# A change to a kernel

A Trainium2 kernel in Tile. Each change is traced through the code before it is run; then its result is given, and at the end why.

## The inputs

From the reference program:

~~~python
D_MODEL = 1024
BATCH = 1
SEQ = 1024
DEPTH = 1
HEAD_DIM = 64
CONV_CH = 256
CONV_WIDTH = 31
N_Q_HEADS = 12
N_KV_HEADS = 4
Q_PER_KV = N_Q_HEADS // N_KV_HEADS
NSA_WIDTH = N_Q_HEADS * HEAD_DIM
MIX_WIDTH = CONV_CH + NSA_WIDTH
KV_WIDTH = N_KV_HEADS * HEAD_DIM
CMP_LEN = 32
CMP_STRIDE = 16
CMP_HIDDEN = 256
SEL_BLOCK = 64
SEL_TOPK = 8
WINDOW = 512
Q_BLOCK = 64
N_BRANCH = 3
FORCED_BONUS = 1000.0
D_FF = -(-8 * D_MODEL // (3 * 256)) * 256
IN_COLS = 2 * CONV_CH + NSA_WIDTH + 6 * KV_WIDTH + N_BRANCH * N_Q_HEADS
EPS = 1e-6
kernel_name = "hymba_conformer_nsa_alibi_trunk"
_drawn_inputs = setup_inputs
def setup_inputs(seed: int = 0) -> dict:
    key = jax.random.key(seed)
    ks = jax.random.split(key, 20)
    f32 = jnp.float32
    def nrm(k, shape, scale):
        return jax.random.normal(k, shape, f32) * scale
    return {
        "x": nrm(ks[0], (BATCH, SEQ, D_MODEL), 1.0),
        "attn_norm": 1.0 + nrm(ks[1], (DEPTH, D_MODEL), 0.05),
        "w_in": nrm(ks[2], (DEPTH, D_MODEL, IN_COLS), D_MODEL ** -0.5),
        "conv_w": nrm(ks[3], (DEPTH, CONV_WIDTH, CONV_CH), CONV_WIDTH ** -0.5),
        "conv_b": nrm(ks[4], (DEPTH, CONV_CH), 0.01),
        "conv_ln_g": 1.0 + nrm(ks[5], (DEPTH, CONV_CH), 0.05),
        "conv_ln_b": nrm(ks[6], (DEPTH, CONV_CH), 0.01),
        "cmp_k_pe": nrm(ks[7], (DEPTH, CMP_LEN, HEAD_DIM), 0.1),
        "cmp_k_w1": nrm(ks[8], (DEPTH, CMP_LEN, HEAD_DIM, CMP_HIDDEN), (CMP_LEN * HEAD_DIM) ** -0.5),
        "cmp_k_w2": nrm(ks[9], (DEPTH, CMP_HIDDEN, HEAD_DIM), CMP_HIDDEN ** -0.5),
        "cmp_v_pe": nrm(ks[10], (DEPTH, CMP_LEN, HEAD_DIM), 0.1),
        "cmp_v_w1": nrm(ks[11], (DEPTH, CMP_LEN, HEAD_DIM, CMP_HIDDEN), (CMP_LEN * HEAD_DIM) ** -0.5),
        "cmp_v_w2": nrm(ks[12], (DEPTH, CMP_HIDDEN, HEAD_DIM), CMP_HIDDEN ** -0.5),
        "w_out": nrm(ks[13], (DEPTH, MIX_WIDTH, D_MODEL), MIX_WIDTH ** -0.5),
        "ffn_norm": 1.0 + nrm(ks[14], (DEPTH, D_MODEL), 0.05),
        "w_gate_up": nrm(ks[15], (DEPTH, D_MODEL, 2 * D_FF), D_MODEL ** -0.5),
        "w_down": nrm(ks[16], (DEPTH, D_FF, D_MODEL), D_FF ** -0.5),
        "final_norm": 1.0 + nrm(ks[17], (D_MODEL,), 0.05),
    }
def setup_inputs(seed=0):
    import zlib
    import numpy as np
    out = dict(_drawn_inputs(seed))
    spreads = {}
    factors = {'conv_b': 8.0,
     'conv_ln_g': 2.922,
     'conv_ln_b': 21.595,
     'cmp_k_pe': 38.743,
     'cmp_v_pe': 2.899}
    for name, (base, spread) in spreads.items():
        noise = np.random.default_rng([zlib.crc32(name.encode()), seed]).standard_normal(out[name].shape)
        drawn = base * np.exp(spread * noise) if base else spread * noise
        out[name] = jnp.asarray(drawn.astype(out[name].dtype))
    for name, factor in factors.items():
        out[name] = (out[name] * factor).astype(out[name].dtype)
    return out
~~~

## The kernel

This version passes the check below. Parts that the changes do not touch are left out, as marked.

~~~python
import math
from contextlib import ExitStack
import numpy as np
import concourse.bass as bass
import concourse.tile as tile
from concourse import mybir
from concourse.masks import make_identity
from concourse._compat import with_exitstack
F32 = mybir.dt.float32
F32R = mybir.dt.float32r
AF = mybir.ActivationFunctionType
ALU = mybir.AluOpType
AX = mybir.AxisListType
PSUM = bass.MemoryType.PSUM
P = 128
T = 1024
DM = 1024
NT = T // P
KT = DM // P
CONV = 256
WIDTH = 31
HEADS = 12
GROUPS = 4
REP = HEADS // GROUPS
HD = 64
DFF = 2816
NF = DFF // P
EPS = 1e-6
SCALE = HD ** -0.5
BIG = 2.0 ** 96
BIG_C = 2.0 ** 104
CLAMP = 2.0 ** 90
FORCED = 1000.0
NEG = -1.0e30
C_Q = 2 * CONV
C_KC = C_Q + HEADS * HD
C_VC = C_KC + 256
C_KS = C_VC + 256
C_VS = C_KS + 256
C_KW = C_VS + 256
C_VW = C_KW + 256
C_G = C_VW + 256
WCH = 1096
def _slopes(n):
    def pow2(m):
        start = 2.0 ** (-8.0 / m)
        return [start ** (i + 1) for i in range(m)]
    c = 2 ** math.floor(math.log2(n))
    s = pow2(n) if c == n else pow2(c) + pow2(2 * c)[0::2][: n - c]
    return [float(v) for v in np.asarray(s, dtype=np.float32)]
SLOPES = _slopes(HEADS)
RATIO_B = 0.9
RATIO_C = 1.8
LEAD_C = 6.0
@with_exitstack
def tile_hymba(ctx: ExitStack, tc, x, attn_norm, w_in, conv_w, conv_b, conv_ln_g, conv_ln_b,
               cmp_k_pe, cmp_k_w1, cmp_k_w2, cmp_v_pe, cmp_v_w1, cmp_v_w2,
               w_out, ffn_norm, w_gate_up, w_down, final_norm, out):
    nc = tc.nc
    dve, act, pool, pe, sp = nc.vector, nc.scalar, nc.gpsimd, nc.tensor, nc.sync
    def open_pool(name, side):
        stack = ExitStack()
        return stack, stack.enter_context(tc.tile_pool(name=name, bufs=1, side=side, reuse_waits="tile"))
    cp = ctx.enter_context(tc.tile_pool(name="const", bufs=1, side="left"))
    wp = ctx.enter_context(tc.tile_pool(name="weights", bufs=3, side="left"))
    ps = ctx.enter_context(tc.tile_pool(name="psum", bufs=4, space=PSUM))
    BANKS = {"s": 2, "t": 2, "o": 2, "z": 2}
    def bank(name, tag="z"):
        return ps.tile([P, 512], F32, tag=tag, name=name, bufs=BANKS[tag])
    q_d = tc.dram_tile([2, HEADS * HD, T], F32, name="q_d")
    ks_d = tc.dram_tile([2, 256, T], F32, name="ks_d")
    kw_d = tc.dram_tile([2, 256, T], F32, name="kw_d")
    vs_d = tc.dram_tile([T, GROUPS, P], F32, name="vs_d")
    vw_d = tc.dram_tile([T, GROUPS, P], F32, name="vw_d")
    mix_d = tc.dram_tile([2, DM, T], F32, name="mix_d")
# ... lines 76 to 78 left out
    ident = cp.tile([P, P], F32, name="ident")
    make_identity(nc, ident)
    mhalf = cp.tile([P, 1], F32, name="mhalf")
    dve.memset(mhalf, -0.5)
    qsc = cp.tile([P, HEADS // 2], F32, name="qsc")
    for h in range(HEADS):
        pool.memset(qsc[(h % 2) * HD:(h % 2 + 1) * HD, h // 2:h // 2 + 1], -SCALE / SLOPES[h])
    gates = cp.tile([P, NT, 36], F32, name="gates")
    kch = cp.tile([P, 256], F32R, name="kch")
    kcl = cp.tile([P, 256], F32R, name="kcl")
    vcs = cp.tile([P, GROUPS, 2, HD], F32R, name="vcs")
    base = cp.tile([P, T + 640], F32, name="base")
    MM = 0.216
    def run(gen):
        for _ in gen:
            pass
    def weave(main, fill, ratio, lead=0.0):
        due = -lead
        for d in main:
            due += d * ratio
            while due > 0:
                d2 = next(fill, None)
                if d2 is None:
                    break
                due -= d2
    class Feed:
        def __init__(self, loads):
            self.loads, self.out, self.n = loads, [], 0
        def get(self):
            self.n += 1
            while len(self.out) < min(self.n + 1, len(self.loads)):
                self.out.append(self.loads[len(self.out)]())
            return self.out[self.n - 1]
    turn = [0, "z"]
    def acc_bank(name):
        turn[0] += 1
        return bank(name, turn[1][turn[0] % len(turn[1])])
    def load_w(parts, a, b, eng=pool):
        raw = wp.tile([P, WCH], F32, tag="raw", name="w_raw", bufs=2)
        hi = wp.tile([P, WCH], F32R, tag="whi", name="w_hi")
        lo = wp.tile([P, WCH], F32R, tag="wlo", name="w_lo")
        n = a * b
        v = raw[:, :n].rearrange("p (k c) -> p k c", k=a)
        for c, src in parts:
            sp.dma_start(v[:, :, c:c + src.shape[-1]], src.rearrange("(k p) c -> p k c", p=P))
        act.copy(hi[:, :n], raw[:, :n])
        eng.tensor_sub(lo[:, :n], raw[:, :n], hi[:, :n].bitcast(F32))
        return (hi[:, :n].rearrange("p (k c) -> p k c", k=a), lo[:, :n].rearrange("p (k c) -> p k c", k=a))
    def split(hi, lo, src):
        act.copy(hi, src)
        dve.tensor_sub(lo, src, hi.bitcast(F32))
    def norm_rows(dst, src, grow, p, tmp):
        ss = p.tile([P, 1], F32, tag="ss", name="ss", bufs=4)
        act.activation(tmp, src, AF.Square, accum_out=ss)
        rs = p.tile([P, 1], F32, tag="rs", name="rs", bufs=4)
        dve.tensor_scalar(rs, ss, 1.0 / DM, EPS, op0=ALU.mult, op1=ALU.add)
        pool.tensor_tensor(rs, rs, mhalf, op=ALU.pow)
        dve.scalar_tensor_tensor(dst, src, rs, grow, op0=ALU.mult, op1=ALU.mult)
    def transpose_tile(src, hhi, hlo, col, tag="t"):
        for jj in range(2):
            b = bank("tp", tag)
            for k in range(4):
                pe.transpose(b[:, k * P:(k + 1) * P], src[:, (jj * 4 + k) * P:(jj * 4 + k + 1) * P], ident)
            b3 = b.rearrange("p (k t) -> p k t", k=4)
            split(hhi[:, jj * 4:jj * 4 + 4, col:col + P], hlo[:, jj * 4:jj * 4 + 4, col:col + P], b3)
    p1_stack, p1 = open_pool("p1", "left")
    pa_stack, pa = open_pool("pa", "right")
    def a4(name):
        return pa.tile([P, DM], F32, tag="a4", name=name, bufs=3)
    def t3(shape, dt, name, bufs=3):
        return p1.tile(shape, dt, tag=name, name=name, bufs=bufs)
    hhi = [p.tile([P, KT, 512], F32R, name=f"hhi{h}") for h, p in enumerate((pa, p1))]
    hlo = [p.tile([P, KT, 512], F32R, name=f"hlo{h}") for h, p in enumerate((pa, p1))]
    xts = []
    for t in range(NT):
        if t < 4:
            if t % 2 == 0:
                x2 = pa.tile([P, 2, DM], F32, tag="xc", name="xt", bufs=2)
            xts.append(x2[:, t % 2, :])
        elif t < 6:
            if t % 2 == 0:
                x2 = p1.tile([P, 2, DM], F32, tag="y", name="xt")
            xts.append(x2[:, t % 2, :])
        else:
            xts.append(p1.tile([P, DM], F32, tag="cacc", name="xt", bufs=2))
        sp.dma_start(xts[t], x[0, t * P:(t + 1) * P, :])
        if t == 0:
            grow = a4("grow")
            sp.dma_start(grow, attn_norm[0].partition_broadcast(P))
    for t in range(NT):
        xt = xts[t]
        xn = a4("xn")
        norm_rows(xn, xt, grow, pa, xn)
        transpose_tile(xn, hhi[t // 4], hlo[t // 4], (t % 4) * P)
    rows = a4("rows")[:, :P]
# ... lines 174 to 182 left out
    cols = p1.tile([P, P], F32, name="cols")
    dve.tensor_copy(cols, rt[:, :P])
    cb = p1.tile([P, NT, 64], F32, name="cb")
# ... lines 186 to 190 left out
    ft = p1.tile([P, NT, 16], F32, name="ft")
# ... lines 192 to 213 left out
    def win_chunk(c0):
        return load_w([(0, w_in[0, :, c0:c0 + P])], KT, P)
    def gemm_t(o, wh, wl, hf):
        n = 0
        for k in range(KT):
            for a, b in ((wh, hhi), (wl, hhi), (wh, hlo)):
                pe.matmul(o, a[:, k, :], b[hf][:, k, :], start=n == 0, stop=n == 3 * KT - 1)
                n += 1
                yield MM
    def project_d(feed, dst, row, halves, scaled=False):
        wh, wl = feed.get()
        for hf in halves:
            o = acc_bank("zo")
            yield from gemm_t(o, wh, wl, hf)
            zh = p1.tile([P, 512], F32R, tag="zh", name="zh", bufs=2)
            zl = p1.tile([P, 512], F32R, tag="zl", name="zl", bufs=2)
            if scaled:
                sc = qsc[:, row // P:row // P + 1]
                act.mul(zh, o, sc)
                dve.scalar_tensor_tensor(zl, o, sc, zh.bitcast(F32), op0=ALU.mult, op1=ALU.subtract)
            else:
                split(zh, zl, o)
            for i, z in ((0, zh), (1, zl)):
                sp.dma_start(dst[i, row:row + P, hf * 512:(hf + 1) * 512], z.bitcast(F32))
    def compress_in(c0, pe_col):
        xh = pa.tile([P, 8, GROUPS, 68], F32R, tag="xc", name="xh", bufs=2)
        xl = pa.tile([P, 8, GROUPS, 68], F32R, tag="xc", name="xl", bufs=2)
        for X in (xh, xl):
            pool.memset(X[:, :, :, 64:68].bitcast(F32), 0.0)
        for s in range(2):
            split(xh[:, :, 0, 64 + s], xl[:, :, 0, 64 + s], cols[:, pe_col + 8 * s:pe_col + 8 * s + 8])
        ws = [win_chunk(c0 + m * P) for m in range(2)]
        for hf in range(2):
            for m in range(2):
                wh, wl = ws[m]
                o = acc_bank("zc")
                run(gemm_t(o, wh, wl, hf))
                for g2 in range(2):
                    for l2 in range(2):
                        src = o[g2 * 64:(g2 + 1) * 64, :].rearrange("p (c j l) -> p j c l", j=8, l=2)[:, :, :, l2]
                        sl = slice(l2 * 64, (l2 + 1) * 64)
                        dh = xh[sl, :, m * 2 + g2, hf * 32:hf * 32 + 32]
                        dl = xl[sl, :, m * 2 + g2, hf * 32:hf * 32 + 32]
                        split(dh, dl, src)
        return xh, xl
    def compress(xh, xl, w1, w2):
        w1f = w1[0].rearrange("l d h -> (l d) h")
        hs = [bank("h0"), bank("h1")]
        n = 0
        for jc in range(4):
            wh, wl = load_w([(0, w1f[jc * 512:(jc + 1) * 512, :])], 4, 256, dve)
            for j4 in range(4):
                j, s = (jc * 4 + j4) % 8, jc // 2
                for a, b in ((wh, xh), (wl, xh), (wh, xl)):
                    for ht in range(2):
                        pe.matmul(hs[ht][:, :264], a[:, j4, ht * P:(ht + 1) * P], b[:, j, :, s:s + 66],
                                  start=n < 2, stop=n >= 94)
                        n += 1
        ah = pa.tile([P, 2, 256], F32R, tag="ah", name="ah")
        al = pa.tile([P, 2, 256], F32R, tag="al", name="al")
        for ht in range(2):
            bc = pa.tile([P, 1], F32, tag="bc", name="bc", bufs=2)
            dve.tensor_copy(bc, hs[ht][:, 64:65])
            af = pa.tile([P, 256], F32, tag="af", name="af")
            act.activation(af.rearrange("p (g n) -> p g n", g=GROUPS),
                           hs[ht][:, :264].rearrange("p (g n) -> p g n", g=GROUPS)[:, :, 0:64],
                           AF.Silu, bias=bc)
            split(ah[:, ht, :], al[:, ht, :], af)
        w2r = pa.tile([P, 2, HD], F32, tag="w2r", name="w2r")
        sp.dma_start(w2r, w2[0].rearrange("(t p) d -> p t d", p=P))
        w2h = pa.tile([P, 2, P], F32R, tag="w2h", name="w2h")
        w2l = pa.tile([P, 2, P], F32R, tag="w2l", name="w2l")
        for c in range(2):
            split(w2h[:, :, c * HD:(c + 1) * HD], w2l[:, :, c * HD:(c + 1) * HD], w2r)
        return ah, al, w2h, w2l
    def compress_k(ah, al, w2h, w2l):
        o = bank("kc", "o")
        n = 0
        for ht in range(2):
            for a, b in ((w2h, ah), (w2l, ah), (w2h, al)):
                pe.matmul(o[:, :256], a[:, ht, :], b[:, ht, :], start=n == 0, stop=n == 5)
                n += 1
        split(kch, kcl, o[:, :256])
    def compress_v(ah, al, w2h, w2l):
        o = bank("vc", "o")
        dup = pa.tile([P, 2, 2, GROUPS, 2, 64], F32R, tag="xc", name="dup", bufs=2)
        dh, dl = dup[:, 0], dup[:, 1]
        for c in range(2):
            for d, a in ((dh, ah), (dl, al)):
                dve.tensor_copy(d[:, :, :, c, :], a.bitcast(F32).rearrange("p t (g n) -> p t g n", g=GROUPS))
        for g in range(GROUPS):
            n = 0
            for ht in range(2):
                for a, b in ((dh, w2h), (dh, w2l), (dl, w2h)):
                    pe.matmul(o[:, g * HD:(g + 1) * HD], a[:, ht, g, :, :], b[:, ht, 0:HD],
                              start=n == 0, stop=n == 5)
                    n += 1
        o3 = o[:, :256].rearrange("p (g d) -> p g d", g=GROUPS)
        split(vcs[:, :, 0, :], vcs[:, :, 1, :], o3)
    def value_loads(c0, g0):
        return [lambda kh=kh: load_w([(0, w_in[0, kh * 512:(kh + 1) * 512, c0:c0 + 256]),
                                      (256, w_in[0, kh * 512:(kh + 1) * 512, C_G + g0:C_G + g0 + 18])], 4, 274)
                for kh in range(2)]
    def values(feed, g0, dst, hf):
        ws = [feed.get(), feed.get()]
        for t in range(hf * 4, hf * 4 + 4):
            o = acc_bank("vo")
            n = 0
            tt = slice((t % 4) * P, (t % 4 + 1) * P)
            for k in range(KT):
                wh, wl = ws[k // 4]
                for a, b in ((hhi, wh), (hhi, wl), (hlo, wh)):
                    pe.matmul(o[:, :274], a[hf][:, k, tt], b[:, k % 4, :], start=n == 0, stop=n == 3 * KT - 1)
                    n += 1
                    yield 0.117
            vv = p1.tile([P, GROUPS, 2, HD], F32R, tag="vv", name="vv", bufs=2)
            split(vv[:, :, 0, :], vv[:, :, 1, :], o[:, :256].rearrange("p (g d) -> p g d", g=GROUPS))
            gt = gates[:, t, g0:g0 + 18]
            act.activation(gt, o[:, 256:274], AF.Exp, scale=-1.0)
            dve.tensor_scalar(gt, gt, 1.0, None, op0=ALU.add)
            dve.reciprocal(gt, gt)
            sp.dma_start(dst[t * P:(t + 1) * P, :, :], vv.bitcast(F32).rearrange("p g s d -> p g (s d)"))
    def conv_in():
        y = p1.tile([P, 2, 30 + T], F32, tag="y", name="y")
        pool.memset(y[:, :, 0:30], 0.0)
        for ct in range(2):
            wvh, wvl = win_chunk(CONV + ct * P)
            wuh, wul = win_chunk(ct * P)
            for hf in range(2):
                ov, ou = acc_bank("cv"), acc_bank("cu")
                run(gemm_t(ov, wvh, wvl, hf))
                run(gemm_t(ou, wuh, wul, hf))
                sg = p1.tile([P, 512], F32, tag="zh", name="sg", bufs=2)
                act.activation(sg, ov, AF.Sigmoid)
                dve.tensor_mul(y[:, ct, 30 + hf * 512:30 + (hf + 1) * 512], ou, sg)
        return y
    def conv_tile(y, ct):
        ac = p1.tile([P, T], F32, tag="cacc", name="cacc", bufs=2)
        dve.tensor_scalar(ac, y[:, ct, 0:T], cols[:, ct:ct + 1], cols[:, 62 + ct:63 + ct], op0=ALU.mult, op1=ALU.add)
        for w in range(1, WIDTH):
            dve.scalar_tensor_tensor(ac, y[:, ct, w:w + T], cols[:, 2 * w + ct:2 * w + ct + 1], ac,
                                     op0=ALU.mult, op1=ALU.add)
        return ac
    def conv_norm(accs):
        for hf in range(2):
            ob = [bank("c0", "s"), bank("c1", "s")]
            for q4 in range(4):
                t = hf * 4 + q4
                b = bank("cl", "t")
                for ct in range(2):
                    pe.transpose(b[:, ct * P:(ct + 1) * P], accs[ct][:, t * P:(t + 1) * P], ident)
                st = p1.tile([P, 6], F32, tag="st", name="st", bufs=2)
                dve.bn_stats(st, b[:, :256])
                mv = p1.tile([P, 2], F32, tag="mv", name="mv", bufs=2)
                dve.bn_aggr(mv, st)
                rs = p1.tile([P, 1], F32, tag="crs", name="crs", bufs=4)
                dve.tensor_scalar(rs, mv[:, 1:2], EPS, None, op0=ALU.add)
                pool.tensor_tensor(rs, rs, mhalf, op=ALU.pow)
                cn = p1.tile([P, 256], F32, tag="cn", name="cn", bufs=2)
                dve.tensor_scalar(cn, b[:, :256], mv[:, 0:1], rs, op0=ALU.subtract, op1=ALU.mult)
                for ct in range(2):
                    pe.transpose(ob[ct][:, q4 * P:(q4 + 1) * P], cn[:, ct * P:(ct + 1) * P], ident)
            for ct in range(2):
                cf = p1.tile([P, 512], F32, tag="cf", name="cf")
                act.activation(cf, ob[ct], AF.Silu, scale=cols[:, 64 + ct:65 + ct], bias=cols[:, 66 + ct:67 + ct])
                zh = p1.tile([P, 512], F32R, tag="zh", name="mh", bufs=2)
                zl = p1.tile([P, 512], F32R, tag="zl", name="ml", bufs=2)
                split(zh, zl, cf)
                for i, z in ((0, zh), (1, zl)):
                    sp.dma_start(mix_d[i, ct * P:(ct + 1) * P, hf * 512:(hf + 1) * 512], z.bitcast(F32))
    def cmp_stage(g, qt):
        i0 = qt * 2
        qc = t3([P, REP, 256], F32R, "qc", 2)
        for w in range(2):
# ... lines 388 to 400 left out
        m = p1.tile([P, 6], F32, tag="cm", name="cm", bufs=3)
# ... lines 402 to 406 left out
        l = p1.tile([P, 6], F32, tag="cl", name="cl", bufs=3)
# ... lines 408 to 416 left out
        pct = t3([P, 3, 2, P], F32R, "pct", 2)
# ... lines 418 to 429 left out
        im = p1.tile([P, 2, 64], F32, tag="im", name="im", bufs=2)
        pool.tensor_tensor(im, s4[:, :, 0, :], s4[:, :, 1, :], op=ALU.add)
        pool.tensor_tensor(im, im, s4[:, :, 2, :], op=ALU.add)
        ib = p1.tile([P, 2, 16], F32, tag="ib", name="ib", bufs=2)
# ... lines 434 to 437 left out
        us = p1.tile([P, 2, 16], F32, tag="us", name="us", bufs=2)
        for il in range(2):
            mx = p1.tile([P, 8], F32, tag="mx", name="mx", bufs=2)
            dve.max(mx, ib[:, il, :])
            dve.match_replace(us[:, il, :], mx, ib[:, il, :], 4.0 * NEG)
        dve.tensor_tensor(us, us, ib, op=ALU.is_equal)
        ut = bank("ut", "t")
        for il in range(2):
            pe.transpose(ut[0:16, il * P:(il + 1) * P], us[:, il, :], ident)
        bt = p1.tile([16, 256], F32, tag="bt", name="bt", bufs=2)
        yield 0.22
        act.mul(bt, ut[0:16, :256], BIG)
        sp.dma_start(bias_d[g, :, (qt - 2) * 256:(qt - 1) * 256], bt)
    def attention(hf, p, bufs, extra, ratio):
        ns = 4 * (hf + 1)
        nw = T if hf else 512
        kb = 80 if hf else 64
        steps = [(g, il, br) for g in range(GROUPS) for il in range(4) for br in (1, 0)]
        kt, vt, q2s, pcts, prs, accs = {}, {}, {}, {}, {}, {}
        def size(st):
            i = hf * 4 + st[1]
            return i + 1 if st[2] == 0 else min(i + 1, 5)
        def load(st):
            g, il, br = st
            i = hf * 4 + il
            if il == 0:
                src = (ks_d, kw_d)[br]
                kk = p.tile([P, 2, ns * P], F32R, tag=f"k{br}", name="kt", bufs=bufs["k"])
                kf = kk.bitcast(F32)
                sl = src[:, g * 64:(g + 1) * 64, :ns * P]
                sp.dma_start(kf[0:64, 0, :], sl[0])
                sp.dma_start(kf[64:128, 0, :], sl[0])
                sp.dma_start(kf[0:64, 1, :], sl[1])
                if br == 1:
                    sp.dma_start(kf[64:128, 1, :], sl[1])
                elif hf:
                    sp.dma_start(kf[64:80, 1, :], hot_d)
                kt[g, br] = kk
                vv = p.tile([P, ns, P], F32R, tag=f"v{br}", name="vt", bufs=bufs["v"])
                sp.dma_start(vv.bitcast(F32), (vs_d, vw_d)[br][:ns * P, g, :].rearrange("(k p) d -> p k d", p=P))
                vt[g, br] = vv
            if br == 1:
                cols_i = slice(i * P, (i + 1) * P)
                q2 = p.tile([P, 2, REP, P], F32R, tag="q", name="q2", bufs=bufs["q"])
                qf = q2.bitcast(F32)
                qs = [q_d[w, g * 192:(g + 1) * 192, cols_i].rearrange("(r d) t -> d r t", d=HD) for w in range(2)]
                sp.dma_start(qf[0:64, 0], qs[0])
                sp.dma_start(qf[64:128, 0], qs[1])
                sp.dma_start(qf[0:64, 1], qs[0])
                if hf:
                    for r in range(REP):
                        sp.dma_start(qf[64:80, 1, r, :], bias_d[g, :, il * P:(il + 1) * P])
                q2s[g, il] = q2
                pct = p.tile([P, REP * P], F32R, tag="pct2", name="pct", bufs=bufs["q"] - 1)
                sp.dma_start(pct.bitcast(F32), pc_d[g, i // 2, :, (i % 2) * REP * P:(i % 2 + 1) * REP * P])
                pcts[g, il] = pct
        def scores(st, r):
            g, il, br = st
            if r == 0:
                load(st)
            i = hf * 4 + il
            nk = size(st)
            k0 = i + 1 - nk
            n = nk * P
            cut = {5: 384, 7: 384}.get(nk, 512)
            edges = [0, n] if n <= 512 else [0, cut, n]
            t0 = T - n if (br == 0 or nk < 5) else T
            if r == 0:
                prs[st] = [p.tile([P, REP], F32, tag="l3", name="l3", bufs=6)]
            l3 = prs[st][0]
            q2, kk_ = q2s[g, il], kt[g, br]
            pr = p.tile([P, nw], F32, tag="pr", name="pr", bufs=bufs["pr"])
            m = 3.0e38
            dur = 0.0
            for a, e in zip(edges, edges[1:]):
                s = bank("s", "s")
                sv = s[:, :e - a]
                kk = slice(k0 * P + a, k0 * P + e)
                pe.matmul(sv, q2[:, 0, r, :], kk_[:, 0, kk], start=True, stop=False)
                if br == 0:
                    pe.matmul(sv, q2[0:kb, 1, r, :], kk_[0:kb, 1, kk], start=False, stop=True)
                else:
                    pe.matmul(sv, q2[:, 0, r, :], kk_[:, 1, kk], start=False, stop=True)
                dur += 2 * max(0.107, (e - a) / 2400.0)
                mn = p.tile([P, 1], F32, tag="m", name="m", bufs=8)
                dve.tensor_tensor_reduce(pr[:, a:e], sv, base[:, t0 + a:t0 + e], SLOPES[g * REP + r], m,
                                         ALU.add, ALU.min, mn)
                m = mn
            act.activation(pr[:, :n], pr[:, :n], AF.Exp, bias=m, scale=-1.0, accum_out=l3[:, r:r + 1])
            prs[st].append(pr)
            if r == REP - 1:
                cf = p.tile([P, REP], F32, tag="cf", name="cf", bufs=6)
                dve.tensor_scalar(l3, l3, 1e-30, None, op0=ALU.max)
                gv = gates[:, i, g * 9:(g + 1) * 9].rearrange("p (r b) -> p r b", b=3)[:, :, 1 + br]
                dve.reciprocal(l3, l3)
                dve.tensor_tensor(cf, gv, l3, op=ALU.mult)
                for r2 in range(REP):
                    x_ = prs[st][1 + r2][:, :n]
                    pool.tensor_tensor(x_, x_, cf[:, r2:r2 + 1].to_broadcast([P, n]), op=ALU.mult)
            return dur
        def transposed(st, kk):
            pt = bank("pt", "t")
            for r in range(REP):
                pe.transpose(pt[:, r * P:(r + 1) * P], prs[st][1 + r][:, kk * P:(kk + 1) * P], ident)
            ph = p.tile([P, REP * P], F32R, tag="ph", name="ph", bufs=bufs["ph"])
            pl = p.tile([P, REP * P], F32R, tag="pl", name="pl", bufs=bufs["ph"])
            split(ph, pl, pt[:, :384])
            return ph, pl
        def product(st, kk, ph, pl):
            g, il, br = st
            i = hf * 4 + il
            nk = size(st)
            dur = 0.32
            if br == 1 and kk == 0:
                accs[g, il] = bank("o", "o")
                pe.matmul(accs[g, il][:, :384], vcs[:, g], pcts[g, il], start=True, stop=False)
                dur += 0.16
            o = accs[g, il]
            v = vt[g, br][:, i + 1 - nk + kk, :]
            last = br == 0 and kk == nk - 1
            pe.matmul(o[:, :384], v, ph, start=False, stop=False)
            pe.matmul(o[:, :384], v, pl, start=False, stop=last)
            if last:
                ou = p.tile([P, 384], F32, tag="ou", name="ou", bufs=2)
                act.copy(ou[64:128, :], o[64:128, :384])
                dve.tensor_tensor(ou[0:64, :], o[0:64, :384], ou[64:128, :], op=ALU.add)
                oh = p.tile([P, 384], F32R, tag="oh", name="oh")
                act.copy(oh[0:64, :], ou[0:64, :])
                pool.tensor_sub(oh[64:128, :], ou[0:64, :], oh[0:64, :].bitcast(F32))
                r0 = CONV + g * 192
                for w in range(2):
                    sp.dma_start(mix_d[w, r0:r0 + 192, i * P:(i + 1) * P].rearrange("(r d) t -> d r t", d=HD),
                                 oh[w * 64:(w + 1) * 64, :].bitcast(F32).rearrange("d (r t) -> d r t", r=REP))
            return dur
        LEAD, LAG = 7.0, 2
        room = bufs["pr"] // REP
        cost = [size(st) * 0.97 * (1 + ratio) for st in steps]
        asked = 0
        pend = []
        for n in range(-1, len(steps)):
            want, ahead = n + 2, 0.0
            while want < len(steps) and want - max(n, 0) < room and ahead < LEAD:
                ahead += cost[want - 1]
                want += 1
            want = min(want, len(steps))
            todo = [(st, r) for st in steps[asked:want] for r in range(REP)]
            asked = max(asked, want)
# ... lines 585 to 587 left out
            for k in range(m):
                if n >= 0:
# ... lines 590 to 592 left out
                    if len(pend) > LAG:
                        yield product(*pend.pop(0))
                while done * m < total * (k + 1):
                    yield scores(*todo[done])
                    done += 1
            for fn in extra.get(n, ()):
                d = fn()
                if d:
                    yield d
        for a in pend:
            yield product(*a)
    xk = compress_in(C_KC, 68)
    y = conv_in()
    accs = [conv_tile(y, 0), conv_tile(y, 1)]
    compress_k(*compress(*xk, cmp_k_w1, cmp_k_w2))
    def q_load(m):
        return lambda: win_chunk(C_Q + m * P)
    def kv_loads():
        return [lambda c=c, m=m: win_chunk(c + m * P) for m in range(2) for c in (C_KW, C_KS)]
    def kv_project(feed, hf):
        for m in range(2):
            for dst in (kw_d, ks_d):
                yield from project_d(feed, dst, m * P, (hf,))
    feed = Feed([q_load(m) for m in range(6)])
# ... lines 617 to 619 left out
    feed = Feed(value_loads(C_VS, 0) + value_loads(C_VW, 18))
    run(values(feed, 0, vs_d, 0))
    run(values(feed, 18, vw_d, 0))
    conv_norm(accs)
    for g in range(GROUPS):
        for qt in range(2):
            run(cmp_stage(g, qt))
    compress_v(*compress(*xv, cmp_v_w1, cmp_v_w2))
    run(kv_project(Feed(kv_loads()), 0))
    pa_stack.close()
    pb_stack, pb = open_pool("pb", "right")
    turn[1] = "z"
    def fill_b():
        feed = Feed([q_load(m) for m in range(6)] + value_loads(C_VS, 0) + value_loads(C_VW, 18) + kv_loads())
        for m in range(6):
            yield from project_d(feed, q_d, m * P, (1,), True)
        yield from values(feed, 0, vs_d, 1)
        yield from values(feed, 18, vw_d, 1)
        ready.append(True)
        yield from kv_project(feed, 1)
    ready = []
    fill = fill_b()
    def flush():
        while not ready:
            next(fill)
    stages = [cmp_stage(g, qt) for g in range(GROUPS) for qt in (2, 3)]
    extra = {}
    CMP0, GAP = 16, 2
    def part(s):
        def go():
            flush()
            return next(s, None)
        return go
    def rest(s):
        def go():
            next(s, None)
            return sum(s, 0.0)
        return go
    for k, s in enumerate(stages):
        at = CMP0 + k * GAP
        extra.setdefault(min(at, 31), []).append(part(s))
        extra.setdefault(min(at + 4, 31), []).append(rest(s))
    BUFS_B = dict(k=2, v=1, q=3, pr=9, ph=3)
    with tc.manual_schedule(engines={mybir.EngineType.PE}):
        for _ in range(24):
            next(fill)
        weave(attention(0, pb, BUFS_B, extra, RATIO_B), fill, RATIO_B)
        run(fill)
    p1_stack.close()
    pb_stack.close()
    pc_stack, pc = open_pool("pc", "right")
    p3_stack, p3 = open_pool("p3", "left")
    def out_loads():
        return [lambda kq=kq, ch=ch, c=c: load_w(
            [(0, w_out[0, (kq * 4 + 2 * c) * P:(kq * 4 + 2 * c + 2) * P, ch * 512:(ch + 1) * 512])], 2, 512)
            for kq in range(2) for ch in range(2) for c in range(2)]
    def ffn_loads(fp):
        return ([lambda c=c: load_w([(0, w_gate_up[0, :, c:c + P])], KT, P)
                 for f in (2 * fp, 2 * fp + 1) for c in (f * P, DFF + f * P)]
                + [lambda f=f: load_w([(0, w_down[0, f * P:(f + 1) * P, :])], 1, DM) for f in (2 * fp, 2 * fp + 1)])
    def out_proj(feed, hf, x1, tags, p):
        for t in range(4):
            sp.dma_start(x1[t], x[0, (hf * 4 + t) * P:(hf * 4 + t + 1) * P, :])
        for kq in range(2):
            mix = [p.tile([P, 4, 512], F32R, tag="act", name="mix", bufs=2) for _ in range(2)]
            for w in range(2):
                sp.dma_start(mix[w].bitcast(F32),
                             mix_d[w, kq * 512:(kq + 1) * 512, hf * 512:(hf + 1) * 512].rearrange("(k p) t -> p k t", p=P))
            for ch in range(2):
                ws = [feed.get(), feed.get()]
                for t in range(4):
                    o = bank("wo", tags[t % len(tags)])
                    n = 0
                    for k in range(4):
                        wh, wl = ws[k // 2]
                        for a, b in ((0, wh), (0, wl), (1, wh)):
                            pe.matmul(o, mix[a][:, k, t * P:(t + 1) * P], b[:, k % 2, :], start=n == 0, stop=n == 11)
                            n += 1
                            yield MM
                    xs = x1[t][:, ch * 512:(ch + 1) * 512]
                    dve.tensor_tensor(xs, o, xs, op=ALU.add)
    def load_row(vec, p):
        g = p.tile([P, DM], F32, tag="grow", name="grow")
        sp.dma_start(g, vec.partition_broadcast(P))
        return g
    def ffn_norm_in(x1, h2, tag, p):
        grow = load_row(ffn_norm[0], p)
        for t in range(4):
            xn = p.tile([P, DM], F32, tag="a4", name="xn")
            norm_rows(xn, x1[t], grow, p, xn)
            yield 4.0
            transpose_tile(xn, h2[0], h2[1], t * P, tag)
            yield 0.9
    def ffn(feed, fp, halves, tags):
        aws = {hf: pools[hf].tile([P, 2, 2, 512], F32R, tag="act", name="aw", bufs=2) for hf in halves}
        nb = 0
        for f2 in range(2):
            f = fp * 2 + f2
            wg = [feed.get(), feed.get()]
            for hf in halves:
# ... lines 720 to 731 left out
                af = p3.tile([P, 512], F32, tag="af", name="af", bufs=2)
# ... lines 733 to 737 left out
        for hf in halves:
            for t in range(4):
                for ch in range(2):
# ... lines 741 to 743 left out
                    for k in range(2):
                        wh, wl = wd[k]
                        for a, b in ((0, wh), (0, wl), (1, wh)):
# ... lines 747 to 749 left out
                            yield MM
                    xs = x1s[hf][t][:, ch * 512:(ch + 1) * 512]
                    dve.tensor_tensor(xs, o, xs, op=ALU.add)
    x1s, h2, pools = {}, {}, {}
    def half_in(feed, hf, p, tags):
        pools[hf] = p
        x1s[hf] = [p.tile([P, DM], F32, name=f"x1_{hf}_{t}") for t in range(4)]
        h2[hf] = [p.tile([P, KT, 512], F32R, name=f"h2_{hf}_{w}") for w in range(2)]
        yield from out_proj(feed, hf, x1s[hf], tags, p)
        yield from ffn_norm_in(x1s[hf], h2[hf], tags[0], p)
    def feed_forward(feed, hf, tags, fps):
        for fp in fps:
            yield from ffn(feed, fp, (hf,), tags)
    def fill_c():
        feed = Feed(out_loads() + [ld for fp in range(NF // 2) for ld in ffn_loads(fp)])
        yield from half_in(feed, 0, p3, "z")
        yield from feed_forward(feed, 0, "z", range(NF // 2))
    BUFS_C = dict(k=1, v=1, q=2, pr=9, ph=3)
    fill = fill_c()
    with tc.manual_schedule(engines={mybir.EngineType.PE}):
        weave(attention(1, pc, BUFS_C, {}, RATIO_C), fill, RATIO_C, LEAD_C)
    run(fill)
    pc_stack.close()
    pd_stack, pd = open_pool("pd", "right")
    tags = "zsotzsot"
    feed = Feed(out_loads() + [ld for fp in range(NF // 2) for ld in ffn_loads(fp)])
    run(half_in(feed, 1, pd, tags))
    run(feed_forward(feed, 1, tags, range(NF // 2)))
    grow = load_row(final_norm, p3)
    for hf in range(2):
        for t in range(4):
            xn = pools[hf].tile([P, DM], F32, tag="act", name="xo", bufs=2)
            norm_rows(xn, x1s[hf][t], grow, pd, xn)
            sp.dma_start(out[0, (hf * 4 + t) * P:(hf * 4 + t + 1) * P, :], xn)
    pd_stack.close()
    p3_stack.close()
_INS = ['x', 'attn_norm', 'w_in', 'conv_w', 'conv_b', 'conv_ln_g', 'conv_ln_b',
        'cmp_k_pe', 'cmp_k_w1', 'cmp_k_w2', 'cmp_v_pe', 'cmp_v_w1', 'cmp_v_w2',
        'w_out', 'ffn_norm', 'w_gate_up', 'w_down', 'final_norm']
_OUTS = [((1, 1024, 1024), 'float32')]
def kernel(**inputs):
# ... lines 791 to 797 left out
    for name in _INS:
        a = _np.ascontiguousarray(inputs[name])
        arrays[f"in_{name}_dram"] = a
        args.append(nc.dram_tensor(f"in_{name}_dram", a.shape, _mybir.dt.from_np(a.dtype), kind="ExternalInput").ap())
    for i, (shape, dtype) in enumerate(_OUTS):
        dt = _mybir.dt.from_np(_np.dtype(dtype))
        args.append(nc.dram_tensor(f"out_{i}_dram", shape, dt, kind="ExternalOutput").ap())
# ... lines 805 to 810 left out
~~~

## The check

Each version is built for the chip and then run in the instruction-level simulator with its race detector on. The run must end, and the outputs must be finite and agree with the reference within bounds. A version can fail by a data race, a semaphore race, a deadlock, NaN or inf, wrong values, a read of memory that it has not written, or a refusal by the build. The simulator fills memory that was never written with NaN and refuses most reads of bytes that still belong to an earlier tile. Tile gives a tile its slot at its first write; tiles of one tag take their slots in the order in which the code first writes them, while other ready work may be reordered; a deadlock over slots is found when the kernel is built. The race detector takes semaphore waits and drains, with what follows from them, as order. Queue order serves between TensorE's matmuls and transposes, except in the row-tile case below; on another engine it does not order a compute instruction's write after an earlier compute instruction's read, whatever the distance. It also counts as data races, when nothing orders them, two engines on one PSUM bank and 32-partition quadrant, reads included; two matmuls from different row tiles of one tiling mode into one bank and quadrant; and two Pool instructions in which different Q7 cores both read or both write the same 16 partitions, the cores being counted from each operand's start partition. A wait on an engine's compute instruction covers its earlier compute instructions. Most reads of SBUF or PSUM bytes last written under another tensor's name are refused, padding included.

## Change 1, to the kernel above

~~~diff
--- before.py
+++ after.py
@@ -49,9 +49,14 @@
     s = pow2(n) if c == n else pow2(c) + pow2(2 * c)[0::2][: n - c]
     return [float(v) for v in np.asarray(s, dtype=np.float32)]
 SLOPES = _slopes(HEADS)
-RATIO_B = 0.9
-RATIO_C = 1.8
-LEAD_C = 6.0
+RATIO_B = 0.8
+RATIO_C = 1.6
+RATIO_D = 0.7
+LEAD_C = 8.0
+LEAD_D = 0.0
+FIRST_B = 24
+CMP_AT = (9, 11, 14, 16, 20, 22, 25, 27)
+CMP_LAT = 3
 @with_exitstack
 def tile_hymba(ctx: ExitStack, tc, x, attn_norm, w_in, conv_w, conv_b, conv_ln_g, conv_ln_b,
                cmp_k_pe, cmp_k_w1, cmp_k_w2, cmp_v_pe, cmp_v_w1, cmp_v_w2,
@@ -95,6 +100,8 @@
     def weave(main, fill, ratio, lead=0.0):
         due = -lead
         for d in main:
+            if d < 0:
+                return
             due += d * ratio
             while due > 0:
                 d2 = next(fill, None)
@@ -142,6 +149,7 @@
             b3 = b.rearrange("p (k t) -> p k t", k=4)
             split(hhi[:, jj * 4:jj * 4 + 4, col:col + P], hlo[:, jj * 4:jj * 4 + 4, col:col + P], b3)
     p1_stack, p1 = open_pool("p1", "left")
+    p2_stack, p2 = open_pool("p2", "left")
     pa_stack, pa = open_pool("pa", "right")
     def a4(name):
         return pa.tile([P, DM], F32, tag="a4", name=name, bufs=3)
@@ -157,10 +165,10 @@
             xts.append(x2[:, t % 2, :])
         elif t < 6:
             if t % 2 == 0:
-                x2 = p1.tile([P, 2, DM], F32, tag="y", name="xt")
+                x2 = p2.tile([P, 2, DM], F32, tag="y", name="xt")
             xts.append(x2[:, t % 2, :])
         else:
-            xts.append(p1.tile([P, DM], F32, tag="cacc", name="xt", bufs=2))
+            xts.append(p2.tile([P, DM], F32, tag="cacc", name="xt", bufs=2))
         sp.dma_start(xts[t], x[0, t * P:(t + 1) * P, :])
         if t == 0:
             grow = a4("grow")
@@ -334,7 +342,7 @@
             dve.reciprocal(gt, gt)
             sp.dma_start(dst[t * P:(t + 1) * P, :, :], vv.bitcast(F32).rearrange("p g s d -> p g (s d)"))
     def conv_in():
-        y = p1.tile([P, 2, 30 + T], F32, tag="y", name="y")
+        y = p2.tile([P, 2, 30 + T], F32, tag="y", name="y")
         pool.memset(y[:, :, 0:30], 0.0)
         for ct in range(2):
             wvh, wvl = win_chunk(CONV + ct * P)
@@ -348,7 +356,7 @@
                 dve.tensor_mul(y[:, ct, 30 + hf * 512:30 + (hf + 1) * 512], ou, sg)
         return y
     def conv_tile(y, ct):
-        ac = p1.tile([P, T], F32, tag="cacc", name="cacc", bufs=2)
+        ac = p2.tile([P, T], F32, tag="cacc", name="cacc", bufs=2)
         dve.tensor_scalar(ac, y[:, ct, 0:T], cols[:, ct:ct + 1], cols[:, 62 + ct:63 + ct], op0=ALU.mult, op1=ALU.add)
         for w in range(1, WIDTH):
             dve.scalar_tensor_tensor(ac, y[:, ct, w:w + T], cols[:, 2 * w + ct:2 * w + ct + 1], ac,
@@ -362,19 +370,19 @@
                 b = bank("cl", "t")
                 for ct in range(2):
                     pe.transpose(b[:, ct * P:(ct + 1) * P], accs[ct][:, t * P:(t + 1) * P], ident)
-                st = p1.tile([P, 6], F32, tag="st", name="st", bufs=2)
+                st = p2.tile([P, 6], F32, tag="st", name="st", bufs=2)
                 dve.bn_stats(st, b[:, :256])
-                mv = p1.tile([P, 2], F32, tag="mv", name="mv", bufs=2)
+                mv = p2.tile([P, 2], F32, tag="mv", name="mv", bufs=2)
                 dve.bn_aggr(mv, st)
-                rs = p1.tile([P, 1], F32, tag="crs", name="crs", bufs=4)
+                rs = p2.tile([P, 1], F32, tag="crs", name="crs", bufs=4)
                 dve.tensor_scalar(rs, mv[:, 1:2], EPS, None, op0=ALU.add)
                 pool.tensor_tensor(rs, rs, mhalf, op=ALU.pow)
-                cn = p1.tile([P, 256], F32, tag="cn", name="cn", bufs=2)
+                cn = p2.tile([P, 256], F32, tag="cn", name="cn", bufs=2)
                 dve.tensor_scalar(cn, b[:, :256], mv[:, 0:1], rs, op0=ALU.subtract, op1=ALU.mult)
                 for ct in range(2):
                     pe.transpose(ob[ct][:, q4 * P:(q4 + 1) * P], cn[:, ct * P:(ct + 1) * P], ident)
             for ct in range(2):
-                cf = p1.tile([P, 512], F32, tag="cf", name="cf")
+                cf = p2.tile([P, 512], F32, tag="cf", name="cf")
                 act.activation(cf, ob[ct], AF.Silu, scale=cols[:, 64 + ct:65 + ct], bias=cols[:, 66 + ct:67 + ct])
                 zh = p1.tile([P, 512], F32R, tag="zh", name="mh", bufs=2)
                 zl = p1.tile([P, 512], F32R, tag="zl", name="ml", bufs=2)
@@ -448,21 +456,19 @@
         yield 0.22
         act.mul(bt, ut[0:16, :256], BIG)
         sp.dma_start(bias_d[g, :, (qt - 2) * 256:(qt - 1) * 256], bt)
-    def attention(hf, p, bufs, extra, ratio):
-        ns = 4 * (hf + 1)
-        nw = T if hf else 512
-        kb = 80 if hf else 64
-        steps = [(g, il, br) for g in range(GROUPS) for il in range(4) for br in (1, 0)]
+    def attention(p, bufs, extra, ratio):
+        steps = [(hf, g, il, br) for hf in range(2) for g in range(GROUPS) for il in range(4) for br in (1, 0)]
         kt, vt, q2s, pcts, prs, accs = {}, {}, {}, {}, {}, {}
         def size(st):
-            i = hf * 4 + st[1]
-            return i + 1 if st[2] == 0 else min(i + 1, 5)
+            i = st[0] * 4 + st[2]
+            return i + 1 if st[3] == 0 else min(i + 1, 5)
         def load(st):
-            g, il, br = st
+            hf, g, il, br = st
             i = hf * 4 + il
+            ns = 4 * (hf + 1)
             if il == 0:
                 src = (ks_d, kw_d)[br]
-                kk = p.tile([P, 2, ns * P], F32R, tag=f"k{br}", name="kt", bufs=bufs["k"])
+                kk = p.tile([P, 2, T], F32R, tag=f"k{br}", name="kt", bufs=bufs["k"])[:, :, :ns * P]
                 kf = kk.bitcast(F32)
                 sl = src[:, g * 64:(g + 1) * 64, :ns * P]
                 sp.dma_start(kf[0:64, 0, :], sl[0])
@@ -472,10 +478,10 @@
                     sp.dma_start(kf[64:128, 1, :], sl[1])
                 elif hf:
                     sp.dma_start(kf[64:80, 1, :], hot_d)
-                kt[g, br] = kk
-                vv = p.tile([P, ns, P], F32R, tag=f"v{br}", name="vt", bufs=bufs["v"])
+                kt[hf, g, br] = kk
+                vv = p.tile([P, NT, P], F32R, tag=f"v{br}", name="vt", bufs=bufs["v"])[:, :ns, :]
                 sp.dma_start(vv.bitcast(F32), (vs_d, vw_d)[br][:ns * P, g, :].rearrange("(k p) d -> p k d", p=P))
-                vt[g, br] = vv
+                vt[hf, g, br] = vv
             if br == 1:
                 cols_i = slice(i * P, (i + 1) * P)
                 q2 = p.tile([P, 2, REP, P], F32R, tag="q", name="q2", bufs=bufs["q"])
@@ -487,12 +493,13 @@
                 if hf:
                     for r in range(REP):
                         sp.dma_start(qf[64:80, 1, r, :], bias_d[g, :, il * P:(il + 1) * P])
-                q2s[g, il] = q2
+                q2s[hf, g, il] = q2
                 pct = p.tile([P, REP * P], F32R, tag="pct2", name="pct", bufs=bufs["q"] - 1)
                 sp.dma_start(pct.bitcast(F32), pc_d[g, i // 2, :, (i % 2) * REP * P:(i % 2 + 1) * REP * P])
-                pcts[g, il] = pct
+                pcts[hf, g, il] = pct
         def scores(st, r):
-            g, il, br = st
+            hf, g, il, br = st
+            kb = 80 if hf else 64
             if r == 0:
                 load(st)
             i = hf * 4 + il
@@ -505,8 +512,8 @@
             if r == 0:
                 prs[st] = [p.tile([P, REP], F32, tag="l3", name="l3", bufs=6)]
             l3 = prs[st][0]
-            q2, kk_ = q2s[g, il], kt[g, br]
-            pr = p.tile([P, nw], F32, tag="pr", name="pr", bufs=bufs["pr"])
+            q2, kk_ = q2s[hf, g, il], kt[hf, g, br]
+            pr = p.tile([P, T], F32, tag="pr", name="pr", bufs=bufs["pr"])
             m = 3.0e38
             dur = 0.0
             for a, e in zip(edges, edges[1:]):
@@ -544,16 +551,16 @@
             split(ph, pl, pt[:, :384])
             return ph, pl
         def product(st, kk, ph, pl):
-            g, il, br = st
+            hf, g, il, br = st
             i = hf * 4 + il
             nk = size(st)
             dur = 0.32
             if br == 1 and kk == 0:
-                accs[g, il] = bank("o", "o")
-                pe.matmul(accs[g, il][:, :384], vcs[:, g], pcts[g, il], start=True, stop=False)
+                accs[hf, g, il] = bank("o", "o")
+                pe.matmul(accs[hf, g, il][:, :384], vcs[:, g], pcts[hf, g, il], start=True, stop=False)
                 dur += 0.16
-            o = accs[g, il]
-            v = vt[g, br][:, i + 1 - nk + kk, :]
+            o = accs[hf, g, il]
+            v = vt[hf, g, br][:, i + 1 - nk + kk, :]
             last = br == 0 and kk == nk - 1
             pe.matmul(o[:, :384], v, ph, start=False, stop=False)
             pe.matmul(o[:, :384], v, pl, start=False, stop=last)
@@ -571,7 +578,7 @@
             return dur
         LEAD, LAG = 7.0, 2
         room = bufs["pr"] // REP
-        cost = [size(st) * 0.97 * (1 + ratio) for st in steps]
+        cost = [size(st) * 0.97 * (1 + ratio[st[0]]) for st in steps]
         asked = 0
         pend = []
         for n in range(-1, len(steps)):
@@ -599,6 +606,8 @@
                 d = fn()
                 if d:
                     yield d
+            if n == len(steps) // 2 - 1:
+                yield -1.0
         for a in pend:
             yield product(*a)
     xk = compress_in(C_KC, 68)
@@ -626,28 +635,36 @@
             run(cmp_stage(g, qt))
     compress_v(*compress(*xv, cmp_v_w1, cmp_v_w2))
     run(kv_project(Feed(kv_loads()), 0))
+    p2_stack.close()
     pa_stack.close()
-    pb_stack, pb = open_pool("pb", "right")
+    pc_stack, pc = open_pool("pc", "right")
     turn[1] = "z"
+    done = set()
     def fill_b():
-        feed = Feed([q_load(m) for m in range(6)] + value_loads(C_VS, 0) + value_loads(C_VW, 18) + kv_loads())
-        for m in range(6):
-            yield from project_d(feed, q_d, m * P, (1,), True)
-        yield from values(feed, 0, vs_d, 1)
-        yield from values(feed, 18, vw_d, 1)
-        ready.append(True)
-        yield from kv_project(feed, 1)
-    ready = []
+        f1 = Feed([q_load(0), q_load(1)] + value_loads(C_VS, 0) + [q_load(2)] + kv_loads()[:2] + value_loads(C_VW, 18)
+                  + [q_load(m) for m in (3, 4, 5)] + kv_loads()[2:])
+        for m in (0, 1):
+            yield from project_d(f1, q_d, m * P, (1,), True)
+        yield from values(f1, 0, vs_d, 1)
+        done.add(0)
+        yield from project_d(f1, q_d, 2 * P, (1,), True)
+        done.add(1)
+        for dst in (kw_d, ks_d):
+            yield from project_d(f1, dst, 0, (1,))
+        yield from values(f1, 18, vw_d, 1)
+        for m in (3, 4):
+            yield from project_d(f1, q_d, m * P, (1,), True)
+        done.add(2)
+        yield from project_d(f1, q_d, 5 * P, (1,), True)
+        done.add(3)
+        for dst in (kw_d, ks_d):
+            yield from project_d(f1, dst, P, (1,))
+        done.add(4)
     fill = fill_b()
-    def flush():
-        while not ready:
-            next(fill)
-    stages = [cmp_stage(g, qt) for g in range(GROUPS) for qt in (2, 3)]
-    extra = {}
-    CMP0, GAP = 16, 2
-    def part(s):
+    def part(g, s):
         def go():
-            flush()
+            while g not in done:
+                next(fill)
             return next(s, None)
         return go
     def rest(s):
@@ -655,19 +672,20 @@
             next(s, None)
             return sum(s, 0.0)
         return go
-    for k, s in enumerate(stages):
-        at = CMP0 + k * GAP
-        extra.setdefault(min(at, 31), []).append(part(s))
-        extra.setdefault(min(at + 4, 31), []).append(rest(s))
-    BUFS_B = dict(k=2, v=1, q=3, pr=9, ph=3)
+    extra = {}
+    for k, at in enumerate(CMP_AT):
+        g, qt = k // 2, 2 + k % 2
+        s = cmp_stage(g, qt)
+        extra.setdefault(min(at, 31), []).append(part(g, s))
+        extra.setdefault(min(at + CMP_LAT, 31), []).append(rest(s))
+    BUFS = dict(k=1, v=1, q=2, pr=9, ph=3)
+    main = attention(pc, BUFS, extra, (RATIO_B, RATIO_C))
     with tc.manual_schedule(engines={mybir.EngineType.PE}):
-        for _ in range(24):
+        for _ in range(FIRST_B):
             next(fill)
-        weave(attention(0, pb, BUFS_B, extra, RATIO_B), fill, RATIO_B)
+        weave(main, fill, RATIO_B)
         run(fill)
     p1_stack.close()
-    pb_stack.close()
-    pc_stack, pc = open_pool("pc", "right")
     p3_stack, p3 = open_pool("p3", "left")
     def out_loads():
         return [lambda kq=kq, ch=ch, c=c: load_w(
@@ -698,6 +716,35 @@
                             yield MM
                     xs = x1[t][:, ch * 512:(ch + 1) * 512]
                     dve.tensor_tensor(xs, o, xs, op=ALU.add)
+    def out_proj_d(hf, x1, tags, p):
+        for t in range(4):
+            sp.dma_start(x1[t], x[0, (hf * 4 + t) * P:(hf * 4 + t + 1) * P, :])
+        def load(kt, ch):
+            raw = p.tile([P, 512], F32, tag="oraw", name="o_raw", bufs=2)
+            hi = p.tile([P, 512], F32R, tag="ohi", name="o_hi", bufs=2)
+            lo = p.tile([P, 512], F32R, tag="olo", name="o_lo", bufs=2)
+            sp.dma_start(raw, w_out[0, kt * P:(kt + 1) * P, ch * 512:(ch + 1) * 512])
+            act.copy(hi, raw)
+            pool.tensor_sub(lo, raw, hi.bitcast(F32))
+            return hi, lo
+        feed = Feed([lambda kt=kq * 4 + k, ch=ch: load(kt, ch) for kq in range(2) for ch in range(2) for k in range(4)])
+        for kq in range(2):
+            mix = [p.tile([P, 4, 512], F32R, tag="act", name="mix", bufs=2) for _ in range(2)]
+            for w in range(2):
+                sp.dma_start(mix[w].bitcast(F32),
+                             mix_d[w, kq * 512:(kq + 1) * 512, hf * 512:(hf + 1) * 512].rearrange("(k p) t -> p k t", p=P))
+            for ch in range(2):
+                os = [bank("wo", tags[t % len(tags)]) for t in range(4)]
+                for k in range(4):
+                    wh, wl = feed.get()
+                    for t in range(4):
+                        for n, (a, b) in enumerate(((0, wh), (0, wl), (1, wh))):
+                            pe.matmul(os[t], mix[a][:, k, t * P:(t + 1) * P], b, start=k == 0 and n == 0,
+                                      stop=k == 3 and n == 2)
+                            yield MM
+                for t in range(4):
+                    xs = x1[t][:, ch * 512:(ch + 1) * 512]
+                    dve.tensor_tensor(xs, os[t], xs, op=ALU.add)
     def load_row(vec, p):
         g = p.tile([P, DM], F32, tag="grow", name="grow")
         sp.dma_start(g, vec.partition_broadcast(P))
@@ -755,8 +802,11 @@
         pools[hf] = p
         x1s[hf] = [p.tile([P, DM], F32, name=f"x1_{hf}_{t}") for t in range(4)]
         h2[hf] = [p.tile([P, KT, 512], F32R, name=f"h2_{hf}_{w}") for w in range(2)]
-        yield from out_proj(feed, hf, x1s[hf], tags, p)
-        yield from ffn_norm_in(x1s[hf], h2[hf], tags[0], p)
+        if feed:
+            yield from out_proj(feed, hf, x1s[hf], tags, p)
+        else:
+            yield from out_proj_d(hf, x1s[hf], tags, p)
+        yield from ffn_norm_in(x1s[hf], h2[hf], tags[0] if feed else "t", p)
     def feed_forward(feed, hf, tags, fps):
         for fp in fps:
             yield from ffn(feed, fp, (hf,), tags)
@@ -764,16 +814,15 @@
         feed = Feed(out_loads() + [ld for fp in range(NF // 2) for ld in ffn_loads(fp)])
         yield from half_in(feed, 0, p3, "z")
         yield from feed_forward(feed, 0, "z", range(NF // 2))
-    BUFS_C = dict(k=1, v=1, q=2, pr=9, ph=3)
     fill = fill_c()
+    tags = "zsotzsot"
     with tc.manual_schedule(engines={mybir.EngineType.PE}):
-        weave(attention(1, pc, BUFS_C, {}, RATIO_C), fill, RATIO_C, LEAD_C)
-    run(fill)
-    pc_stack.close()
-    pd_stack, pd = open_pool("pd", "right")
-    tags = "zsotzsot"
-    feed = Feed(out_loads() + [ld for fp in range(NF // 2) for ld in ffn_loads(fp)])
-    run(half_in(feed, 1, pd, tags))
+        weave(main, fill, RATIO_C, LEAD_C)
+        pc_stack.close()
+        pd_stack, pd = open_pool("pd", "right")
+        feed = Feed([ld for fp in range(NF // 2) for ld in ffn_loads(fp)])
+        weave(half_in(None, 1, pd, "so"), fill, RATIO_D, LEAD_D)
+        run(fill)
     run(feed_forward(feed, 1, tags, range(NF // 2)))
     grow = load_row(final_norm, p3)
     for hf in range(2):
~~~

### Trace

1. The diff in order.
   - Constants: ratios are retuned; `CMP_AT`, `CMP_LAT`, `FIRST_B` are new.
   - `weave` returns on a negative `d`.
   - A left pool `p2` takes `y`, `cacc`, `st`, `mv`, `crs`, `cn`, `cf` from `p1`.
   - `attention` spans both halves (64 steps, `hf` in the key). K, V and `pr` tiles take full-`T` shapes. It yields -1.0 after step 31.
   - `p2` closes and `pc` opens before phase B; `pb` goes.
   - `fill_b` is reordered and marks `done`; stages wait per group. The buffers become k=1, q=2 throughout.
   - `out_proj_d` is new: tags `oraw`, `ohi`, `olo` in `pd`, four open banks on "so".
   - `half_in` branches on `feed`. `pc` closes and `pd` opens inside the manual schedule, and half 1's output projection is woven with `fill_c`.

2. Pool move. Does anything use `p2` after `p2_stack.close()`? `conv_in`, `conv_tile` and `conv_norm(accs)` all run earlier, and `cmp_stage`, `project_d` and `values` use `p1`. Left-side nesting holds: `p1`, then `p2`, closed in reverse. In phase A only the owner changes. Closed.

3. Space, phase B. `pc`: k0 and k1 16384, v 8192, q 6144, pct2 1536, pr 9×4096 = 36864, ph/pl 9216, ou 3072, oh 1536, small 640: 83584 bytes. The old `pb`: 16384 + 4096 + 9216 + 3072 + 18432 + 9216 + 3072 + 1536 + 640 = 65664. Growth is 17920. `p2` frees y 8432, cacc 8192, cn and cf 2048 each, small 256: 20976. Phase B shrinks.

4. Space, last phase. const: 512+32+32+1152+1024+1024+2048+6656 = 12480. weights: 8×4384 = 35072. `p3`: x1 16384, h2 32768, act 16384, grow 4096, a4 4096, ss/rs 256, af 4096: 78080. `pd`: the same without af, 73984, plus oraw/ohi/olo 6×2048 = 12288: 86272. Sum 211904. The Trainium skill's SBUF page gives about 208 KiB usable, so about 900 bytes remain. Parts of `ffn` are left out; a further tile there could tip it, but the printed tiles fit.

5. Feed order. Loads: q0, q1, VS×2, q2, KW0, KS0, VW×2, q3, q4, q5, KW1, KS1. Gets in `fill_b`: m=0,1; `values(f1, 0, vs_d, 1)` takes two; m=2; kw, ks at row 0; `values(f1, 18, ...)` two; 3, 4; 5; kw, ks at row P. They match. `values` holds two weight pairs with one prefetched, three `whi` slots for three. Closed.

6. Group readiness. Group 0 needs q rows 0–191 (m=0,1) and gates 0:18: both precede `done.add(0)`. Group 1, rows 192–383, ends at m=2, `done.add(1)`. Group 2, rows 384–575, ends at m=4, with gates 18:36 already made. Group 3, rows 576–767, ends at m=5. The `done` counter inside `attention` is its own local because of `done += 1`, so the outer set is not shadowed in `part`. The inside of `cmp_stage` is partly left out; its printed signature is unchanged.

7. Does the look-ahead read half 1's DRAM before it is written? `room` = 9 // 3 = 3, so trip n asks up to step n+2. Step 32 `(1,0,0,1)` is asked at n=30, step 33 at n=31; both are group 0. They read `q_d` rows 0–191, `kw_d`/`ks_d` rows 0–63, all of `vw_d`/`vs_d` for g=0, `bias_d[0]` and `pc_d[0,2]`. `part(2, s)` at 20 has forced the fill past kw/ks row 0 and `vw_d`. Group 0's stages end at 9+3=12 and 11+3=14. Step 40, group 1, comes after the pause, and `run(fill)` finishes row P before that. Closed.

8. Are stages left over when `p1` closes? The last rest is at 27+3 = 30, below 31, and the yield of -1.0 comes after the extras of 31. `main` is a named generator, so the return in `weave` does not close it. Pending products use `pc` only.

9. Two products of step 31 are still in `pend` at the pause, one of which writes `mix_d` for group 3. Could `fill_c` read `mix_d` half 0 first? `weave` starts with due = -8 at ratio 1.6, so main must yield 5 units first. The two products pop on the first two trips of step 32, at 0.32 each, plus part of step 34's scores: each is 2×(384+256)/2400 = 0.53, 1.6 for three. That is well under 5. The read follows in program order, so the dependency is tracked. `mix_d` half 1 is read only after `main` is exhausted.

10. Slots with k=1, q=2, v=1. At n=6 step 8 asks k1 anew; its last readers, step 6's scores, were emitted at n=4. v1's new DMA needs step 6's products, which follow on TensorE and do not need the new tile; its first reader is step 8's product. k0 at n=7 follows step 7's scores from n=5. q for step 8 takes the il=2 slot, whose scores are past. The half boundary, step 32 at n=30, repeats this. `pr`: steps n, n+1, n+2 take nine slots; step n-1 is fully transposed before. No cycle appears.

11. Unwritten bytes in the larger tiles. For hf=0 `kk` is cut to 512 columns and keys end at (i+1)·128 ≤ 512; `kb` is 64, so rows 64–79 go unread. For hf=1, `hot_d` and `bias_d` fill rows 64–79 of both operands, and kb=80. `pr` is written and read in `:n`. V rows reach index i ≤ 3. Nothing uncovered is read.

12. `out_proj_d`. The loads run kq, ch, k, the same order as the gets; the prefetch is one, with two slots, and load k+1 reuses k-1, whose matmuls are emitted. `os` takes s, o, s, o, two each, within `BANKS`; each accumulates in its own bank with start at k=0, n=0 and stop at k=3, n=2, so one bank's flag clearing cannot reach another's. The adds follow before the next ch. GpSimd subtracts SBUF operands only. `ffn_norm_in` uses "t" while `fill_c` holds only "z", and the main `feed` is untouched until `feed_forward`, so weight slots do not interleave.

13. `pd` tiles lie over `pc`; `reuse_waits="tile"` orders their first writes after `pc`'s accessors, all emitted by then. `x1s[1]`, `h2[1]` and `pools[1]` are set before `feed_forward`.

14. Forecast: no certain fault was met. The riskiest new access is the half-1 load at n=30, closed by `while g not in done` together with the order in `fill_b`. The last phase's margin is thin, about 900 bytes. A pass is expected.

Verdict before the run: it passes the check (chance of passing: 81 in 100).

### Result

The version passed the check.

## Why change 1 passed

A near version deadlocked:

~~~text
DeadlockException: Deadlock detected!
Tile w_hi_10980 (needed by I-10983, InstTensorCopy from kernel.py::131) is waiting for a slot of tag 'whi' of pool 'weights' (bufs=3); all of that tag's slots are held by w_hi_10768, w_hi_10927, w_hi_10933.
Tile w_raw_10991 (needed by I-10994, InstDMACopy from kernel.py::130) is waiting for a slot of tag 'raw' of pool 'weights' (bufs=2); all of that tag's slots are held by w_raw_10979, w_raw_10985.
Tile mix_11198 (needed by I-11200, InstDMACopy from kernel.py::704) is waiting for a slot of tag 'act' of pool 'pd' (bufs=2); all of that tag's slots are held by mix_10975, mix_10976.
[cut]
~~~

From that version to this one:

~~~diff
--- before.py
+++ after.py
@@ -717,4 +717,33 @@
                     xs = x1[t][:, ch * 512:(ch + 1) * 512]
                     dve.tensor_tensor(xs, o, xs, op=ALU.add)
+    def out_proj_d(hf, x1, tags, p):
+        for t in range(4):
+            sp.dma_start(x1[t], x[0, (hf * 4 + t) * P:(hf * 4 + t + 1) * P, :])
+        def load(kt, ch):
+            raw = p.tile([P, 512], F32, tag="oraw", name="o_raw", bufs=2)
+            hi = p.tile([P, 512], F32R, tag="ohi", name="o_hi", bufs=2)
+            lo = p.tile([P, 512], F32R, tag="olo", name="o_lo", bufs=2)
+            sp.dma_start(raw, w_out[0, kt * P:(kt + 1) * P, ch * 512:(ch + 1) * 512])
+            act.copy(hi, raw)
+            pool.tensor_sub(lo, raw, hi.bitcast(F32))
+            return hi, lo
+        feed = Feed([lambda kt=kq * 4 + k, ch=ch: load(kt, ch) for kq in range(2) for ch in range(2) for k in range(4)])
+        for kq in range(2):
+            mix = [p.tile([P, 4, 512], F32R, tag="act", name="mix", bufs=2) for _ in range(2)]
+            for w in range(2):
+                sp.dma_start(mix[w].bitcast(F32),
+                             mix_d[w, kq * 512:(kq + 1) * 512, hf * 512:(hf + 1) * 512].rearrange("(k p) t -> p k t", p=P))
+            for ch in range(2):
+                os = [bank("wo", tags[t % len(tags)]) for t in range(4)]
+                for k in range(4):
+                    wh, wl = feed.get()
+                    for t in range(4):
+                        for n, (a, b) in enumerate(((0, wh), (0, wl), (1, wh))):
+                            pe.matmul(os[t], mix[a][:, k, t * P:(t + 1) * P], b, start=k == 0 and n == 0,
+                                      stop=k == 3 and n == 2)
+                            yield MM
+                for t in range(4):
+                    xs = x1[t][:, ch * 512:(ch + 1) * 512]
+                    dve.tensor_tensor(xs, os[t], xs, op=ALU.add)
     def load_row(vec, p):
         g = p.tile([P, DM], F32, tag="grow", name="grow")
@@ -774,6 +803,9 @@
         x1s[hf] = [p.tile([P, DM], F32, name=f"x1_{hf}_{t}") for t in range(4)]
         h2[hf] = [p.tile([P, KT, 512], F32R, name=f"h2_{hf}_{w}") for w in range(2)]
-        yield from out_proj(feed, hf, x1s[hf], tags, p)
-        yield from ffn_norm_in(x1s[hf], h2[hf], tags[0], p)
+        if feed:
+            yield from out_proj(feed, hf, x1s[hf], tags, p)
+        else:
+            yield from out_proj_d(hf, x1s[hf], tags, p)
+        yield from ffn_norm_in(x1s[hf], h2[hf], tags[0] if feed else "t", p)
     def feed_forward(feed, hf, tags, fps):
         for fp in fps:
@@ -789,6 +821,6 @@
         pc_stack.close()
         pd_stack, pd = open_pool("pd", "right")
-        feed = Feed(out_loads() + [ld for fp in range(NF // 2) for ld in ffn_loads(fp)])
-        weave(half_in(feed, 1, pd, "so"), fill, RATIO_D, LEAD_D)
+        feed = Feed([ld for fp in range(NF // 2) for ld in ffn_loads(fp)])
+        weave(half_in(None, 1, pd, "so"), fill, RATIO_D, LEAD_D)
         run(fill)
     run(feed_forward(feed, 1, tags, range(NF // 2)))
~~~

It could most easily have broken where `weave(half_in(None, 1, pd, "so"), fill, RATIO_D, LEAD_D)` interleaves two weight consumers while TensorE is under `tc.manual_schedule`.

At that point the paused `fill_c` still holds `weights` tiles it has yet to multiply. In the near version half 1 ran `out_proj`, whose `ws = [feed.get(), feed.get()]` asks `load_w` for three more `whi` tiles, out of `bufs=3`.

The message fits. `mix_10975` and `mix_10976` hold both `act` slots of `pd`, so half 1 had begun. `w_hi_10980`, numbered just after them, is its first weight. It waits on `w_hi_10768`, `w_hi_10927` and `w_hi_10933`, numbered before half 1's first load; `attention` takes no `weights` tile, so they are the fill's. The fill's matmuls that would free them come later in TensorE's fixed order than half 1's first matmul, which needs `w_hi_10980`. The waits for a third `raw` and for `mix_11198` follow from that.

The passing version loads these weights in `out_proj_d` under `oraw`, `ohi` and `olo` of `pd`, two slots each. The new half-1 `Feed` is first asked in `feed_forward`, after `run(fill)`. So only the fill uses `weights` during the weave.

The deciding rule, a held slot whose release is queued behind its waiter, comes from the message and the code's order.

On a chip. No chip run of this version is shown, and a pass in the simulator leaves that open.

The trace in hindsight. The forecast was right. Step 12 decided it: the new tags rotate on their own, and "the main `feed` is untouched until `feed_forward`, so weight slots do not interleave". It did not spell out the cycle that sharing `whi` would make.

One figure is slightly off: step 3 leaves `y` at 8432 bytes where it pads small tiles to 32. Padded, `y` is 8448 and `p2` frees 20992, so its conclusion stands. The other recounted sums hold: 83584, 65664 and 211904. So do the 14 loads against 14 gets, and the request for step 32 at n=30.

Steps 4, 6, 9 and 10 lean partly on left-out lines: `ffn`, `cmp_stage` and the middle of `attention`'s loop. The pass settles for this build the doubts on the last phase's margin, on the one-buffer K, V and `pct2` tiles, and on the two late products before `mix_d` is read.

To carry over. When two generators are woven under a fixed TensorE order, count the slots of every tag both draw from, prefetch included: if the paused one holds what the other's next matmul needs, and its release is queued behind that matmul, the build deadlocks. Separate tags remove that wait if each side's own rotation closes.
